# A change to a kernel

A Trainium2 kernel in Tile. Each change is traced through the code before it is run; then its result is given, and at the end why.

## The inputs

From the reference program:

~~~python
D_MODEL = 1024
BATCH = 1
SEQ = 1024
DEPTH = 2
GRID_W = 64
CTX_LEN = 256
N_EVEN = (DEPTH + 1) // 2
N_ODD = DEPTH // 2
EPS = 1e-6
ML_HEADS = 4
ML_DK = 64
ML_DV = 128
ML_CHUNK = 64
SC_WIDTH = D_MODEL // 2
CONV_K = 3
HYB_SIZES = (ML_HEADS * ML_DK, ML_HEADS * ML_DK, ML_HEADS * ML_DV, ML_HEADS * ML_DV, 4 * ML_HEADS, SC_WIDTH, SC_WIDTH, SC_WIDTH)
HYB_IN = sum(HYB_SIZES)
HYB_OUT = ML_HEADS * ML_DV + SC_WIDTH
ATT_HEADS = 16
KV_HEADS = 4
HEAD_DIM = 64
ATT_IN = (ATT_HEADS + 2 * KV_HEADS) * HEAD_DIM
Q_BLOCK = 128
ROPE_THETA = 10000.0
MLP_HIDDEN = 4 * D_MODEL
kernel_name = "hybrid_mlstm_conv_gqa_dit_trunk"
_drawn_inputs = setup_inputs
def setup_inputs(seed: int = 0) -> dict:
    key = jax.random.key(seed)
    ks = jax.random.split(key, 20)
    nrm = lambda k, shape, s: jax.random.normal(k, shape, jnp.float32) * s
    d = D_MODEL
    ig_b = nrm(ks[11], (N_EVEN, 2, ML_HEADS), 0.1)
    fg_b = jnp.linspace(3.0, 6.0, ML_HEADS, dtype=jnp.float32)[None, None, :] + nrm(ks[12], (N_EVEN, 2, ML_HEADS), 0.1)
    return {
        "x": nrm(ks[0], (BATCH, SEQ, d), 1.0),
        "c": nrm(ks[1], (BATCH, d), 1.0),
        "ctx": nrm(ks[2], (BATCH, CTX_LEN, d), 1.0),
        "c_ctx": nrm(ks[3], (d,), 1.0),
        "ada_w": nrm(ks[4], (DEPTH, d, 6 * d), d ** -0.5),
        "ada_b": nrm(ks[5], (DEPTH, 6 * d), 0.02),
        "norm1_g": 1.0 + nrm(ks[6], (DEPTH, d), 0.05),
        "norm2_g": 1.0 + nrm(ks[7], (DEPTH, d), 0.05),
        "mlp_w1": nrm(ks[8], (DEPTH, d, MLP_HIDDEN), d ** -0.5),
        "mlp_w2": nrm(ks[9], (DEPTH, MLP_HIDDEN, d), MLP_HIDDEN ** -0.5),
        "hyb_w_in": nrm(ks[10], (N_EVEN, d, HYB_IN), d ** -0.5),
        "hyb_gate_b": jnp.stack([ig_b, fg_b], axis=2).reshape(N_EVEN, 4 * ML_HEADS),
        "mlstm_norm_g": 1.0 + nrm(ks[13], (N_EVEN, ML_HEADS * ML_DV), 0.05),
        "conv_w": nrm(ks[14], (N_EVEN, CONV_K, SC_WIDTH), CONV_K ** -0.5),
        "hyb_w_out": nrm(ks[15], (N_EVEN, HYB_OUT, d), HYB_OUT ** -0.5),
        "att_w_in": nrm(ks[16], (N_ODD, d, ATT_IN), d ** -0.5),
        "q_norm_g": 1.0 + nrm(ks[17], (N_ODD, HEAD_DIM), 0.05),
        "k_norm_g": 1.0 + nrm(ks[18], (N_ODD, HEAD_DIM), 0.05),
        "att_w_out": nrm(ks[19], (N_ODD, ATT_HEADS * HEAD_DIM, d), (ATT_HEADS * HEAD_DIM) ** -0.5),
    }
def setup_inputs(seed=0):
    import zlib
    import numpy as np
    out = dict(_drawn_inputs(seed))
    spreads = {}
    factors = {'mlstm_norm_g': 6.503, 'q_norm_g': 8.0, 'k_norm_g': 8.0}
    for name, (base, spread) in spreads.items():
        noise = np.random.default_rng([zlib.crc32(name.encode()), seed]).standard_normal(out[name].shape)
        drawn = base * np.exp(spread * noise) if base else spread * noise
        out[name] = __import__('jax').numpy.asarray(drawn.astype(out[name].dtype))
    for name, factor in factors.items():
        out[name] = (out[name] * factor).astype(out[name].dtype)
    return out
~~~

## The kernel

This version passes the check below. Parts that the changes do not touch are left out, as marked.

~~~python
from contextlib import ExitStack
from functools import partial
import numpy as np
import concourse.bass as bass
import concourse.tile as tile
from concourse import mybir
from concourse.masks import make_identity
from concourse._compat import with_exitstack
F32 = mybir.dt.float32
F32R = mybir.dt.float32r
AF = mybir.ActivationFunctionType
ALU = mybir.AluOpType
AX = mybir.AxisListType
PSUM = bass.MemoryType.PSUM
DRAM = bass.MemoryType.DRAM
P = 128
D = 1024
SEQ = 1024
CTX = 256
KT = D // P
TBS = [(0, 512), (512, 512), (1024, 256)]
EPS = 1e-6
NEG = -1.0e30
HIDDEN = 4096
KEYS = SEQ + CTX
NTT = KEYS // P
def rope_tables():
    half = 32
# ... lines 29 to 38 left out
def trunk(ctx, tc, a, out):
    nc = tc.nc
    sp, act, dve, pool, pe = nc.sync, nc.scalar, nc.vector, nc.gpsimd, nc.tensor
    def opened(name, bufs=1, space=None, side=None):
        kw = {"space": space} if space is not None else {}
        if side is not None:
            kw["side"] = side
        return tc.tile_pool(name=name, bufs=bufs, reuse_waits="tile", **kw)
    const = ctx.enter_context(opened("const"))
    act_pool = ctx.enter_context(opened("act", 4))
    raw_pool = ctx.enter_context(opened("raw", 3))
    hl_pool = ctx.enter_context(opened("hl", 8))
    wctx = ExitStack()
    ctx.callback(wctx.close)
    hc_pool = wctx.enter_context(opened("hc", 2))
    dram = ctx.enter_context(opened("dram", 1, DRAM))
# ... lines 55 to 57 left out
    def psum():
        return ps_pool.tile([P, 512], F32, name="ps", tag="ps")
    ident = const.tile([P, P], F32, name="ident")
    make_identity(nc, ident)
    ones_f = const.tile([P, P], F32, name="ones_f")
# ... lines 63 to 71 left out
    def split(hi, lo, src, hi_eng=None, lo_eng=None):
        (hi_eng or act.copy)(out=hi, in_=src)
        (lo_eng or pool).tensor_tensor(out=lo, in0=src, in1=hi.bitcast(F32), op=ALU.subtract)
    def load_raw(src, shape):
        r = raw_pool.tile([P] + shape, F32, name="raw", tag="raw")
        sp.dma_start(out=r, in_=src)
        return r
    def load_split(src, shape, lo_eng=None, r=None):
        r = r or load_raw(src, shape)
        hi = hl_pool.tile([P] + shape, F32R, name="whi", tag="hl")
        lo = hl_pool.tile([P] + shape, F32R, name="wlo", tag="hl")
        split(hi, lo, r, lo_eng=lo_eng)
        return hi, lo
    def kt_view(w, c0, n):
        return w[:, c0:c0 + n].rearrange("(kt p) c -> p kt c", p=P)
# ... lines 87 to 91 left out
    sp.dma_start(out=rows1[0:8, :], in_=vec_rows(a["c"][0]))
    sp.dma_start(out=rows1[8:16, :], in_=vec_rows(a["c_ctx"]))
    sp.dma_start(out=rows1[16:64, :], in_=vec_rows(a["ada_b"][0]))
    sp.dma_start(out=rows1[64:72, :], in_=vec_rows(a["norm1_g"][0]))
    sp.dma_start(out=rows1[72:80, :], in_=vec_rows(a["norm1_g"][1]))
    sp.dma_start(out=rows1[80:88, :], in_=vec_rows(a["norm2_g"][0]))
    sp.dma_start(out=rows1[88:96, :], in_=vec_rows(a["norm2_g"][1]))
    sp.dma_start(out=rows1[96:108, :], in_=a["conv_w"][0].rearrange("k (r p) -> (k r) p", p=P))
    rows2 = pre_pool.tile([48, P], F32, name="rows2")
    sp.dma_start(out=rows2, in_=vec_rows(a["ada_b"][1]))
# ... lines 102 to 117 left out
    n1g = [cols[:, 48:56], cols[:, 56:64]]
    n2g = [cols[:, 64:72], cols[:, 72:80]]
    convw = cols[:, 80:92].rearrange("p (k i) -> p k i", k=3)
    pre.close()
    mod = [const.tile([P, 48, 2], F32, name=f"mod{l}") for l in range(2)]
    def ada_chunks(layer, chunks, tiles, rows_of):
        for ch in chunks:
# ... lines 125 to 139 left out
            dve.tensor_tensor(
                out=mod[layer][:, ch * 4:ch * 4 + 4, :],
                in0=tp[:, 0:8].rearrange("p (i w) -> p i w", w=2),
                in1=ada_bias[layer][:, ch * 4:ch * 4 + 4].unsqueeze(2).broadcast_to([P, 4, 2]),
                op=ALU.add,
            )
            yield
    bigs = [act_pool.tile([P, KT, 512], F32, name="ada", tag="act") for _ in range(4)]
    def quarters():
        big = bigs.pop(0)
        for q in range(4):
            yield big[:, q * 2:q * 2 + 2]
# ... lines 152 to 163 stand in the diff
                        accs.append(p.tile([P, 512], F32, name=f"aacc{w}", tag=f"aacc{w}"))
                    for k in range(2):
                        kt = q * 2 + k
                        c = cvec[:, kt, w:w + 1]
                        if kt == 0:
                            dve.tensor_scalar(out=accs[w], in0=r[:, k, :], scalar1=c, scalar2=None, op0=ALU.mult)
                        else:
                            dve.scalar_tensor_tensor(out=accs[w], in0=r[:, k, :], scalar=c, in1=accs[w], op0=ALU.mult, op1=ALU.add)
                yield
            for w in w_of(ch):
                tp = psum()
# ... lines 175 to 180 left out
    def step(it, n=1):
        for _ in range(n):
            if next(it, "end") == "end":
                return
    def norm_cols(layer, which, g):
        t = const.tile([P, 8, 2], F32, name=f"ng{layer}{which}")
        lo = 8 if which == 1 else 32
        n = 1 if (layer, which) == (1, 2) else 2
        dve.scalar_tensor_tensor(
            out=t[:, :, 0:n], in0=mod[layer][:, lo:lo + 8, 0:n], scalar=1.0,
            in1=g.unsqueeze(2).broadcast_to([P, 8, n]), op0=ALU.add, op1=ALU.mult)
        return t
    def new_xT(p, n=3):
        return [p.tile([P, KT, TBS[b][1]], F32, name=f"xT{b}") for b in range(n)]
    xs = ExitStack()
    x_pool = xs.enter_context(opened("x", 1, side="right"))
    xT = new_xT(x_pool)
    def load_x(tt, raw=False):
        src = a["x"][0][tt * P:(tt + 1) * P, :] if tt < 8 else a["ctx"][0][(tt - 8) * P:(tt - 7) * P, :]
        r = raw_pool.tile([P, D], F32, name="xr", tag="raw") if raw else hl_pool.tile([P, D], F32, name="xr", tag="hl")
        sp.dma_start(out=r, in_=src)
        b, off = tt // 4, (tt % 4) * P
        for half in range(2):
            tp = psum()
            for i in range(4):
                kt = half * 4 + i
                pe.transpose(tp[:, i * P:(i + 1) * P], r[:, kt * P:(kt + 1) * P], ident)
            eng = dve.tensor_copy if half else act.copy
            eng(out=xT[b][:, half * 4:half * 4 + 4, off:off + P], in_=tp.rearrange("p (i t) -> p i t", i=4))
    def new_h(b):
        n = TBS[b][1]
        if b < 2:
# ... lines 213 to 232 stand in the diff
        def stat(self):
            p, n = self.p, self.n
            ss = psum()
            pe.matmul(ss[:, 0:n], ones_r, self.hi, start=True, stop=False)
            pe.matmul(ss[:, 0:n], ones_r, self.lo, start=False, stop=True)
            self.rstd = self.keep([P, n], F32, name="rstd")
            act.activation(out=self.rstd, in_=ss[:, 0:n], func=AF.Ln, scale=1.0 / D, bias=eps_t)
            act.activation(out=self.rstd, in_=self.rstd, func=AF.Exp, scale=-0.5)
        def scaled(self, tiles):
            self.xn = [t[:, k, :] for t in tiles for k in range(4)]
            for kt, t in enumerate(self.xn):
                (dve if kt % 2 else pool).tensor_tensor(out=t, in0=self.xt[:, kt, :], in1=self.rstd, op=ALU.mult)
        def modulate(self, h):
            for kt in range(KT):
                hi, lo = h[0][:, kt, :], h[1][:, kt, :]
                ga, sh = self.g[:, kt, 0:1], self.shift[:, kt, 0:1]
                t = self.p.tile([P, self.n], F32, name="t", tag="t", bufs=2)
                if kt % 2:
                    dve.tensor_scalar(out=t, in0=self.xn[kt], scalar1=ga, scalar2=None, op0=ALU.mult)
                    act.activation(out=hi, in_=t, func=AF.Identity, bias=sh)
                    dve.scalar_tensor_tensor(out=lo, in0=t, scalar=sh, in1=hi.bitcast(F32), op0=ALU.add, op1=ALU.subtract)
                else:
                    act.activation(out=t, in_=self.xn[kt], func=AF.Identity, scale=ga, bias=sh)
                    split(hi, lo, t, lo_eng=dve)
        def apply(self):
# ... lines 258 to 264 stand in the diff
                    act.activation(out=hi[:, kt, :], in_=t, func=AF.Identity, bias=sh)
                    dve.scalar_tensor_tensor(out=lo[:, kt, :], in0=t, scalar=sh, in1=hi[:, kt, :].bitcast(F32), op0=ALU.add, op1=ALU.subtract)
                else:
                    pool.tensor_tensor(out=t, in0=self.xt[:, kt, :], in1=self.rstd, op=ALU.mult)
                    act.activation(out=t, in_=t, func=AF.Identity, scale=ga, bias=sh)
                    split(hi[:, kt, :], lo[:, kt, :], t, hi_eng=dve.tensor_copy if kt % 4 == 1 else None, lo_eng=dve)
            return hi, lo
    def mm3(ps, whi, wlo, hhi, hlo, start=True, stop=True, goes_on=False):
        pe.matmul(ps, whi, hhi, start=start, stop=False, skip_group_check=goes_on)
        pe.matmul(ps, whi, hlo, start=False, stop=False, skip_group_check=goes_on)
        pe.matmul(ps, wlo, hhi, start=False, stop=stop, skip_group_check=goes_on)
    def proj(ps, w, h, n):
        for kt in range(KT):
            mm3(ps[:, 0:n], w[0][:, kt, :], w[1][:, kt, :], h[0][:, kt, :], h[1][:, kt, :], kt == 0, kt == KT - 1)
    def add_gated(xT, b, m, ps, layer, gate):
        n, w = TBS[b][1], 0 if b < 2 else 1
        dve.scalar_tensor_tensor(
            out=xT[b][:, m, :], in0=ps[:, 0:n], scalar=mod[layer][:, gate * 8 + m, w:w + 1],
            in1=xT[b][:, m, :], op0=ALU.mult, op1=ALU.add)
# ... lines 284 to 286 left out
    nctx = ExitStack()
    np_ = nctx.enter_context(opened("nrm", 1, side="right"))
    s1 = mod[0][:, 0:8, :]
    norms = {}
    conv_w = lambda i: [load_split(kt_view(w_in, c0 + i * P, P), [KT, P], lo_eng=dve if i < 2 else None) for c0 in (2064, 2576, 1552)]
    def start(b, tts, keep=None):
        for tt in tts:
            load_x(tt, tt in (4, 5, 6))
        nb = Norm(np_, xT[b], b, None, s1, keep)
        norms[b] = nb
        for kt in range(KT):
            nb.square(kt, pool if b == 2 and kt % 2 == 0 else dve)
    def run_all(it):
        for _ in it:
# ... lines 301 to 307 left out
    norms[0].scaled([hc_pool.tile([P, 4, 512], F32, name="xn", tag="hc") for _ in range(2)])
    wc = conv_w(0)
    run_all(ada_chunks(0, (1, 3), quarters, np_rows))
    g1 = norms[0].g = norm_cols(0, 1, n1g[0])
# ... lines 312 to 358 left out
        norms[b].g = g1
        h[b] = norms[b].apply()
    def first(b, j):
        if (b, j) == (0, 0):
            normed(2)
            start(1, range(4, 8))
        if (b, j) == (2, 0):
            normed(1)
# ... lines 367 to 384 left out
    def park(b, layer):
        t = dram.tile([P, KT, TBS[b][1]], F32, name=f"park{layer}{b}")
        for q in range(4):
            sp.dma_start(out=t[:, 2 * q:2 * q + 2, :], in_=xT[b][:, 2 * q:2 * q + 2, :])
        return t
    def unpark(back, parked, b):
        for q in range(4):
            sp.dma_start(out=back[b][:, 2 * q:2 * q + 2, :], in_=parked[b][:, 2 * q:2 * q + 2, :])
    parked0 = [park(b, 0) for b in range(3)]
# ... lines 394 to 404 left out
    sp.dma_start(out=gbias, in_=a["hyb_gate_b"][0].unsqueeze(0).broadcast_to([P, 16]))
    mg = gt.tile([P, 512], F32, name="mg")
    sp.dma_start(out=mg, in_=a["mlstm_norm_g"][0].unsqueeze(0).broadcast_to([P, 512]))
    def tok_slice(tt):
        return tt // 4, (tt % 4) * P
    def load_cols(w, c0, n, lo_eng=None):
# ... lines 411 to 413 left out
        for kt in range(KT):
# ... lines 415 to 425 left out
    for half in (1, 0):
# ... lines 427 to 457 left out
        for f, src in ((0, ig_all), (1, fg_all)):
# ... lines 459 to 488 left out
        seq = gp([1, 2, 8, NTT], F32, name="seq")
# ... lines 490 to 534 left out
        sp.dma_start(out=u_d, in_=un)
        sp.dma_start(out=a_d, in_=av)
        yield
        gcp = psum()
        for k, src in enumerate((tg, wv, ev)):
# ... lines 540 to 543 left out
    for half in range(2):
# ... lines 545 to 578 left out
    mT.append(hc_pool.tile([P, 2, 4, 256], F32R, name="mT2", tag="hc"))
# ... lines 580 to 588 left out
        sp.dma_start(out=ub, in_=u_d[r0:r0 + 4, :].unsqueeze(0).broadcast_to([P, 4, P]))
# ... lines 590 to 601 left out
            kw = mw.tile([P, 4, 64], F32, name="kw", tag="kw", bufs=3)
# ... lines 603 to 609 left out
        first = tt not in kept
# ... lines 611 to 648 left out
        first = step == 0
# ... lines 650 to 679 left out
        sp.dma_start(out=gso, in_=gso_d[tt].rearrange("p (h v) -> p h v", h=4))
# ... lines 681 to 689 left out
    def turn(tt, ht):
# ... lines 691 to 695 left out
        hi, lo = mT[b][:, 0, :, off:off + P], mT[b][:, 1, :, off:off + P]
        split(hi, lo, tv, lo_eng=dve)
    def mlstm_out(b, m, py):
        n, ms = TBS[b][1], slice(m * P, (m + 1) * P)
        for i in range(4):
            mm3(py[:, 0:n], wm[i][0][:, ms], wm[i][1][:, ms], mT[b][:, 0, i, :], mT[b][:, 1, i, :], i == 0, i == 3)
# ... lines 702 to 704 left out
    sc, done, turned = {}, [], []
    nv = len(visits)
    BACK, FILL, NFILL, WHEN = 2, 19, 2, (1, 5)
    held = []
    for n in range(-3, nv + 3 + BACK):
# ... lines 710 to 720 left out
        if len(turned) > BACK or n > nv + 1 and turned:
            turn(*turned.pop(0))
        if done:
            r = done.pop(0)
            if r is not None:
                combine(*r)
                turned.append(r)
        if 0 <= n < nv:
            ub, _, aq, _ = sc.pop(n)
# ... lines 730 to 841 stand in the diff
            if p not in raws:
# ... lines 843 to 849 stand in the diff
                comb(s2, s1, a11, ALU.subtract)
                ss[p] = s1, s2
                v = s2
            elif i == 5:
                v = ss[p][0]
            elif i == 7:
                v = new()
                comb(v, a11, a21, ALU.subtract)
            elif i == 3:
                v = ss.pop(p)[1]
                comb(v, a12, v, ALU.subtract)
# ... lines 861 to 863 left out
        def products(p, i):
            if i in (1, 2, 5):
                bank = psum()
                if i == 1:
                    X[p] = bank
                elif i == 2:
                    Z[p] = bank
                else:
                    Z[p] = bank
# ... lines 873 to 885 stand in the diff
            act.activation(out=c, in_=c, func=AF.Square)
            return c
        def spill(p, i, t):
            sp.dma_start(out=hid_d[p // GROUP][i, :, p % GROUP, :], in_=t)
        def after(p, i):
            if i == 1:
                us[p, 1] = copied(X[p])
            elif i == 2:
                cs[p, 12] = squared(Z[p], us.pop((p, 1)))
            elif i == 6:
                us[p, 6] = copied(X[p])
            elif i == 5:
                us[p, 5] = copied(Z[p])
            elif i == 7:
                cs[p, 21] = squared(X[p], us.pop((p, 5)))
                spill(p, 2, cs[p, 21])
            elif i == 3:
                cs[p, 11] = squared(Z[p], us.pop((p, 6)))
                spill(p, 1, cs[p, 11])
            else:
# ... lines 906 to 912 stand in the diff
                comb(t2, b22, t1, ALU.subtract)
                spill(p, 6, t2)
                comb(b12, b22, b12, ALU.subtract)
                spill(p, 7, b12)
# ... lines 917 to 923 stand in the diff
        for n in range(LOOK):
            prep(*seq[n])
        late = []
        for n, (p, i) in enumerate(seq):
            if n + LOOK < len(seq):
                prep(*seq[n + LOOK])
            products(p, i)
            if n < len(early):
                late.append((p, i))
                if n + 1 == len(early):
                    begin()
                    for x in late:
                        after(*x)
            else:
# ... lines 938 to 944 stand in the diff
        new = lambda: sp_.tile([P, 512], F32, name="ssum", tag="ssum", bufs=10)
        def load(c):
            raws[c] = [act_pool.tile([P, GROUP, D], F32, name=f"w2{e}", tag="act") for e in "eo"]
            for q in range(GROUP):
                for e in range(2):
                    r0 = (2 * (c * GROUP + q) + e) * P
                    sp.dma_start(out=raws[c][e][:, q, :], in_=w2[r0:r0 + P, :])
        def prep(c, i, q):
            if c not in raws:
# ... lines 954 to 976 left out
            ts[c, i, q] = hl_pair(fetched[c, i, q // 2][:, q % 2], [512])
        X, Z = [None] * 4, [None] * 4
        GOES = {1: (0, 1), 2: (0, 1), 6: (0, 0), 5: (1, 0), 7: (1, 0), 3: (0, 0), 4: (1, 1)}
        def one(c, i, q, j):
            banks = X if i in (1, 6, 7, 4) else Z
            if q == 0 and FIRST[i]:
                banks[j] = psum()
            w, t, js = ws[c, i, q], ts[c, i, q], slice(j * P, (j + 1) * P)
            mm3(banks[j], w[:, 0, js], w[:, 1, js], t[:, 0], t[:, 1], FIRST[i] and q == 0, q == GROUP - 1, True)
# ... lines 986 to 991 stand in the diff
        for n, (c, i, q) in enumerate(items):
            if n + LOOK < len(items):
                prep(*items[n + LOOK])
            last = c == NPAIR // GROUP - 1
            if not (last and i == 4):
                for j in range(4):
                    one(c, i, q, j)
            elif q == GROUP - 1:
# ... lines 1000 to 1041 stand in the diff
        wv.extend(load_cols(a["att_w_in"][0], 1280, 256))
        for tt in (8, 9, 0, 1, 2, 3):
            pv = psum() if tt % 2 == 0 else pv
            half = pv[:, tt % 2 * 256:tt % 2 * 256 + 256]
            proj_tok(half, wv, h1, tt, 256)
            held.append((tt, half))
            if len(held) == LASTV:
                last()
        wk.extend(load_cols(a["att_w_in"][0], 1024, 256))
        for tt in (8, 9, 0, 1, 2, 3):
# ... lines 1052 to 1062 stand in the diff
    kst = [ap_.tile([P, 4, 2, TBS[b][1]], F32R, name=f"kst{b}") for b in range(3)]
    vst = ap_.tile([P, NTT * 4, 3, 64], F32R, name="vst")
    q_d = dram.tile([16, P, SEQ], F32, name="q_d")
    def score(k, qa_, nm, ps, pe, dve):
        i, qt, c = k // 12, k // 3 % 4, k % 3
        kv, n = i % 16 // 4, TBS[c][1]
        pe.matmul(ps[:, 0:n], qa_[:, qt * P:(qt + 1) * P], kst[c][:, kv, 0, :], start=True, stop=True)
        dve.tensor_reduce(out=nm[:, qt, c:c + 1], in_=ps[:, 0:n], axis=AX.X, op=ALU.max, negate=True)
    with opened("rope", 1, side="right") as rp:
        tab = hc_pool.tile([P, 2, 2, 8, 64], F32, name="tab", tag="hc")
        spill = hc_pool.tile([P, 4, 4, P], F32R, name="spill", tag="hc")
# ... lines 1074 to 1090 left out
        def heads(ps, tt, which):
            gq, rc, rs_ = gains[:, which], tab[:, which, 0], tab[:, which, 1]
            pv = ps[:, 0:256].rearrange("p (h d) -> p h d", h=4)
            if tt % 2:
                room = lambda i: rp.tile([P, 4, 64], F32, name="ef"[i], tag="ef"[i], bufs=2)
            else:
                room = lambda i: spill[:, 2 + i, tt // 2 % 2 * 2:tt // 2 % 2 * 2 + 2].rearrange("p a (b d) -> p (a b) d", b=2).bitcast(F32)
# ... lines 1098 to 1137 left out
        late = []
# ... lines 1139 to 1185 left out
        for keep in (2, 1, 0):
# ... lines 1187 to 1195 left out
        def __init__(self, engine):
            self.engine = engine
# ... lines 1198 to 1204 left out
    with opened("s", 3, PSUM) as scp, opened("st", 3, PSUM) as stp, opened("av", 2, PSUM) as avp, \
            opened("prob", 4, side="right") as bp, opened("sm", 4, side="right") as sm:
        blocks = [(b, hd) for b in range(2) for hd in range(16)]
        nb = len(blocks)
# ... lines 1209 to 1213 left out
            nms[i] = sm.tile([P, 4, 3], F32, name="nm", tag="nm")
# ... lines 1215 to 1234 left out
            pf = bp.tile([P, 512], F32, name="pf", tag="pf", bufs=PF)
            act_.activation(out=pf, in_=st, func=AF.Exp)
            pts[i, kt] = pf
        def part(i, kt):
            pf = pts[i, kt]
# ... lines 1240 to 1253 left out
        def finish(i):
            b, hd = blocks[i]
            if hd % 2 == 0:
                ofs[0] = ofs.get(0) or raw_pool.tile([P, 2, 512], F32, name="of", tag="raw")
            of, av = ofs[0], avs.pop(i)
            hs = slice((hd % 2) * 64, (hd % 2) * 64 + 64)
            act_.copy(out=of[hs, 0], in_=av[0:64])
            act_.activation(out=of[hs, 1], in_=av[64:128], func=AF.Ln)
            if hd % 2:
                act_.activation(out=of[:, 1], in_=of[:, 1], func=AF.Exp, scale=-1.0)
                outs.append((k + WAIT, i, of))
        def keep(i, of):
# ... lines 1266 to 1268 left out
        chunks = [(i, kt) for i in range(nb) for kt in range(NTT)]
# ... lines 1270 to 1272 left out
        PF, WAIT = 5, 3
        early = []
        qa[0], qa[1], nms[0] = ahead[:, 0], ahead[:, 1], nm0
        nms[1] = sm.tile([P, 4, 3], F32, name="nm", tag="nm")
# ... lines 1277 to 1307 left out
    ps_pool = ps_ctx.enter_context(opened("ps2", 8, PSUM))
    w_out = a["att_w_out"][0]
    lctx, rctx, x0ctx, x1ctx = ExitStack(), ExitStack(), ExitStack(), ExitStack()
    tbp = lctx.enter_context(opened("tb", 1))
    raw2 = lctx.enter_context(opened("raw2", 3))
    xT = [x1ctx.enter_context(opened("x1b", 1, side="right")).tile([P, KT, 512], F32, name="xT1")]
    np_ = rctx.enter_context(opened("nrm", 1, side="right"))
    xT.insert(0, x0ctx.enter_context(opened("x0b", 1, side="right")).tile([P, KT, 512], F32, name="xT0"))
    unpark(xT, parked1, 0)
    def att_out(b, m, py):
# ... lines 1318 to 1389 stand in the diff
    xT = new_xT(xctx.enter_context(opened("x3", 1)), 2)
    for b in (1, 0):
        unpark(xT, parked2, b)
    sp_ = sctx.enter_context(opened("fc2w", 1, side="right"))
    def put(b, kts=range(KT)):
        for tk in range(b * 4, b * 4 + 4):
            off = tok_slice(tk)[1]
            o = hl_pool.tile([P, 512], F32, name="part", tag="hl")
            tp = psum()
            for i in range(4):
                pe.transpose(tp[:, i * P:(i + 1) * P], xT[b][:, kts[i], off:off + P], ident)
# ... lines 1401 to 1409 stand in the diff
    fast_fc2(1, xT, sp_, hid_d, then)
    sctx.close()
    xctx.close()
    xs.close()
_INS = ['x', 'c', 'ctx', 'c_ctx', 'ada_w', 'ada_b', 'norm1_g', 'norm2_g', 'mlp_w1', 'mlp_w2', 'hyb_w_in', 'hyb_gate_b',
        'mlstm_norm_g', 'conv_w', 'hyb_w_out', 'att_w_in', 'q_norm_g', 'k_norm_g', 'att_w_out']
_OUTS = [((1, SEQ, D), "float32")]
def kernel(**inputs):
    import concourse.bacc as _bacc
# ... lines 1419 to 1421 left out
    arrays, args = {}, {}
    for name, v in [(n, inputs[n]) for n in _INS] + [("rope_c", cos), ("rope_s", sin)]:
        v = np.ascontiguousarray(v)
        arrays[f"in_{name}_dram"] = v
        args[name] = nc.dram_tensor(f"in_{name}_dram", v.shape, mybir.dt.from_np(v.dtype), kind="ExternalInput").ap()
# ... lines 1427 to 1432 left out
~~~

## The check

Each version is built for the chip and then run in the instruction-level simulator with its race detector on. The run must end, and the outputs must be finite and agree with the reference within bounds. A version can fail by a data race, a semaphore race, a deadlock, NaN or inf, wrong values, a read of memory that it has not written, or a refusal by the build. The simulator fills memory that was never written with NaN and refuses most reads of bytes that still belong to an earlier tile. Tile gives a tile its slot at its first write; tiles of one tag take their slots in the order in which the code first writes them, while other ready work may be reordered; a deadlock over slots is found when the kernel is built.

## Change 1, to the kernel above

~~~diff
--- before.py
+++ after.py
@@ -152,12 +152,12 @@
     def raws():
         while True:
             yield raw_pool.tile([P, 2, 512], F32, name="raw", tag="raw")
-    def ada_steps(p, layer, chunks, both):
+    def ada_steps(p, layer, chunks, both, raw_tile=None):
         w_of = lambda ch: (0, 1) if both(ch) else (0,)
         for ch in chunks:
             accs = []
             for q in range(4):
-                r = p.tile([P, 2, 512], F32, name="araw", tag="araw", bufs=2)
+                r = raw_tile() if raw_tile else p.tile([P, 2, 512], F32, name="araw", tag="araw", bufs=2)
                 sp.dma_start(out=r, in_=a["ada_w"][layer][q * 256:(q + 1) * 256, ch * 512:(ch + 1) * 512].rearrange("(kt p) c -> p kt c", p=P))
                 for w in w_of(ch):
                     if q == 0:
@@ -213,20 +213,21 @@
             return tuple(act_pool.tile([P, KT, n], F32R, name=f"h{b}{s}", tag="act") for s in "hl")
         return tuple(hc_pool.tile([P, KT, n], F32R, name=f"h{b}{s}", tag="hc") for s in "hl")
     class Norm:
-        def __init__(self, p, xt, b, g, shift, keep=None):
-            self.p, self.xt, self.b, self.g, self.shift = p, xt, b, g, shift
+        def __init__(self, p, xt, b, g, shift, keep=None, tbufs=2):
+            self.p, self.xt, self.b, self.g, self.shift, self.tbufs, self.done = p, xt, b, g, shift, tbufs, 0
             self.keep = keep or partial(p.tile, tag="rstd")
             self.n = TBS[b][1]
         def square(self, kt, add=dve):
             p, n = self.p, self.n
-            if kt == 0:
+            self.done += 1
+            if self.done == 1:
                 self.acc = p.tile([P, n], F32, name="acc", tag="acc")
                 act.activation(out=self.acc, in_=self.xt[:, kt, :], func=AF.Square)
             else:
                 sq = p.tile([P, n], F32, name="sq", tag="sq", bufs=2)
                 act.activation(out=sq, in_=self.xt[:, kt, :], func=AF.Square)
                 add.tensor_tensor(out=self.acc, in0=self.acc, in1=sq, op=ALU.add)
-            if kt == KT - 1:
+            if self.done == KT:
                 self.hi = p.tile([P, n], F32R, name="ahi", tag="ahi")
                 self.lo = p.tile([P, n], F32R, name="alo", tag="sq", bufs=2)
                 split(self.hi, self.lo, self.acc, hi_eng=dve.tensor_copy, lo_eng=dve)
@@ -258,7 +259,7 @@
             p, n, w = self.p, self.n, 0 if self.b < 2 else 1
             hi, lo = new_h(self.b)
             for kt in range(KT):
-                t = p.tile([P, n], F32, name="t", tag="t", bufs=2)
+                t = p.tile([P, n], F32, name="t", tag="t", bufs=self.tbufs)
                 ga, sh = self.g[:, kt, w:w + 1], self.shift[:, kt, w:w + 1]
                 if kt % 4 == 3:
                     dve.scalar_tensor_tensor(out=t, in0=self.xt[:, kt, :], scalar=ga, in1=self.rstd, op0=ALU.mult, op1=ALU.mult)
@@ -730,112 +731,23 @@
             done.append(outputs(*visits[n], ub, aq))
     assert not done and not turned
     ml.close()
-    x_pool = xs.enter_context(opened("x", 1, side="right"))
-    xT = new_xT(x_pool)
-    for b in range(3):
-        unpark(xT, parked0, b)
-    g2 = norm_cols(0, 2, n2g[0])
-    def project_out(p, bs, emit, xT, layer, g, h):
-        pend = None
-        for b in bs:
-            nb = Norm(p, xT[b], b, g, mod[layer][:, 24:32, :])
-            for m in range(KT):
-                py = held.pop(0) if held and b == 2 else psum()
-                if b < 2:
-                    emit(b, m, py)
-                add_gated(xT, b, m, py, layer, 2)
-                nb.square(m)
-                if m == WHEN[pend is not None and pend.b == 2] and pend is not None:
-                    pend.stat()
-                    h[pend.b] = pend.apply()
-            pend = nb
-        def finish():
-            pend.stat()
-            h[pend.b] = pend.apply()
-        return finish
-    def mlp(layer, h, xT, fp, head, last, first=lambda: None, extra=lambda: None, close=lambda: None, then=None, close_tail=lambda last: last(), done=lambda b: None):
-        w1, w2 = a["mlp_w1"][layer], a["mlp_w2"][layer]
-        nb, nm = len(h), HIDDEN // P
-        wa, wb, hid = {}, {}, {}
-        def fc1(m, b, quick=False):
-            n = TBS[b][1]
-            pf = psum()
-            proj(pf, wa[m], h[b], n)
-            s = fp.tile([P, n], F32, name="s", tag="s", bufs=2)
-            act.activation(out=s, in_=pf[:, 0:n], func=AF.Relu)
-            (dve if quick else pool).tensor_tensor(out=s, in0=s, in1=s, op=ALU.mult)
-            hid[m, b] = [fp.tile([P, n], F32R, name=f"s{x}", tag=f"s{x}", bufs=5) for x in "hl"]
-            split(*hid[m, b], s, lo_eng=dve)
-        def fc2(ms, b, then=lambda j: None):
-            n = TBS[b][1]
-            s_ = [hid.pop((m, b)) for m in ms]
-            for j in range(KT):
-                js = slice(j * P, (j + 1) * P)
-                py = psum()
-                for m, (shi, slo) in zip(ms, s_):
-                    mm3(py[:, 0:n], wb[m][0][:, js], wb[m][1][:, js], shi, slo, m == ms[0], m == ms[-1])
-                add_gated(xT, b, j, py, layer, 5)
-                then(j)
-        def get1(m, lo_eng=None):
-            wa[m] = load_split(kt_view(w1, m * P, P), [KT, P], lo_eng)
-        def get2(m, lo_eng=None):
-            wb[m] = load_split(w2[m * P:(m + 1) * P, :], [D], lo_eng)
-        get1(0)
-        get1(1)
-        get2(0, dve)
-        get2(1)
-        for b in head:
-            fc1(0, b, b == head[-1])
-            if b == head[0]:
-                first()
-            fc1(1, b, b == head[-1])
-            if b == head[-1]:
-                get1(2, dve)
-                fc1(2, head[0])
-            fc2((0, 1), b)
-        for m in range(2, nm - 1):
-            get2(m)
-            get1(m + 1)
-            for b in range(nb):
-                if (m, b) != (2, head[0]):
-                    fc1(m, b)
-                if m > 2:
-                    fc2((m - 1,), b)
-                if b < 2 or m % 8 == 3:
-                    extra()
-        get2(nm - 1)
-        close()
-        fc1(nm - 1, last[0], True)
-        for i, b in enumerate(last):
-            if i + 1 < nb:
-                fc1(nm - 1, last[i + 1], True)
-            after = then(b) if then else lambda j: None
-            def each(j):
-                after(j)
-                if j == 2 and i:
-                    done(last[i - 1])
-            fc2((nm - 2, nm - 1), b, each)
-        close_tail(partial(done, last[-1]))
     ORDER = (1, 2, 6, 5, 7, 3, 4)
     FIRST = {1: True, 2: True, 5: True, 6: False, 7: False, 3: False, 4: False}
     NPAIR = HIDDEN // P // 2
-    GROUP = 4
+    GROUP, CB, SB, UB = 4, 7, (3, 7), (3, 6)
     def comb(out, a_, b_, op, eng=None):
         (eng or dve).tensor_tensor(out=out, in0=a_, in1=b_, op=op)
     def hl_pair(src, n, lo_eng=None):
         w = hl_pool.tile([P, 2] + n, F32R, name="w", tag="hl")
         split(w[:, 0], w[:, 1], src, lo_eng=lo_eng or dve)
         return w
-    def fast_fc1(layer, tb, wp, raw_pools, hid_d, head, begin=lambda: None, extra=lambda: None):
+    def fast_fc1(layer, tb, wp, raw_tile, hid_d, head, begin=lambda: None, extra=lambda: None):
         w1 = a["mlp_w1"][layer]
         raws, ss, ws, X, Z, us, cs = {}, {}, {}, {}, {}, {}, {}
-        count = [0]
         def load(p):
             raws[p] = []
             for k in range(2):
-                rp = raw_pools[count[0] % len(raw_pools)]
-                count[0] += 1
-                r = rp.tile([P, 4, 256], F32, name="raw", tag="raw")
+                r = raw_tile([P, 4, 256])
                 sp.dma_start(out=r, in_=w1[k * 512:(k + 1) * 512, p * 256:(p + 1) * 256].rearrange("(kt p) c -> p kt c", p=P))
                 raws[p].append(r)
         def prep(p, i):
@@ -843,7 +755,7 @@
                 load(p)
             r0, r1 = raws[p]
             a11, a21, a12, a22 = r0[:, :, 0:P], r0[:, :, P:256], r1[:, :, 0:P], r1[:, :, P:256]
-            new = lambda: wp.tile([P, 4, P], F32, name="ssum", tag="ssum", bufs=4)
+            new = lambda: wp.tile([P, 4, P], F32, name="ssum", tag="ssum", bufs=SB[layer])
             if i == 6:
                 s1, s2 = new(), new()
                 comb(s1, a21, a22, ALU.add)
@@ -873,13 +785,13 @@
             bank = X[p] if i in (1, 6, 7, 4) else Z[p]
             w, t = ws.pop((p, i)), tb[i]
             for kt in range(4):
-                mm3(bank, w[:, 0, kt], w[:, 1, kt], t[:, 0, kt], t[:, 1, kt], FIRST[i] and kt == 0, kt == 3, True)
+                mm3(bank, w[:, 0, kt], w[:, 1, kt], t[0][:, kt], t[1][:, kt], FIRST[i] and kt == 0, kt == 3, True)
         def copied(bank):
-            u = wp.tile([P, 512], F32, name="u", tag="u", bufs=3)
+            u = wp.tile([P, 512], F32, name="u", tag="u", bufs=UB[layer])
             act.copy(out=u, in_=bank)
             return u
         def squared(bank, add=None):
-            c = wp.tile([P, 512], F32, name="c", tag="c", bufs=9)
+            c = wp.tile([P, 512], F32, name="c", tag="c", bufs=CB)
             if add is not None:
                 comb(c, bank, add, ALU.add)
             act.activation(out=c, in_=bank if add is None else c, func=AF.Relu)
@@ -906,7 +818,7 @@
                 b11, b12, b21 = (cs.pop((p, n)) for n in (11, 12, 21))
                 b22 = squared(X[p])
                 spill(p, 3, b22)
-                new = lambda: wp.tile([P, 512], F32, name="c", tag="c", bufs=9)
+                new = lambda: wp.tile([P, 512], F32, name="c", tag="c", bufs=CB)
                 t1, t2, t4 = new(), new(), new()
                 comb(t1, b12, b11, ALU.subtract)
                 spill(p, 5, t1)
@@ -917,7 +829,7 @@
                 comb(t4, b21, t2, ALU.subtract)
                 spill(p, 4, t4)
         early = [(p, i) for p in range(head) for i in (1, 2)]
-        seq = early + [(p, i) for p in range(head) for i in ORDER[2:]] + [(p, i) for p in range(head, NPAIR) for i in ORDER]
+        seq = early + [(p, i) for i in ORDER[2:] for p in range(head)] + [(p, i) for p in range(head, NPAIR) for i in ORDER]
         for p in range(head):
             load(p)
         LOOK = 3
@@ -938,7 +850,7 @@
                 after(p, i)
             if i == 4:
                 extra()
-    def fast_fc2(layer, xT, sp_, hid_d, then=lambda b, ks: None):
+    def fast_fc2(layer, xT, sp_, hid_d, then=lambda b, k: None):
         w2 = a["mlp_w2"][layer]
         raws, ss, ws, ts, fetched = {}, {}, {}, {}, {}
         items = [(c, i, q) for c in range(NPAIR // GROUP) for i in ORDER for q in range(GROUP)]
@@ -986,6 +898,8 @@
             if q == GROUP - 1:
                 half, b = GOES[i]
                 add_gated(xT, b, half * 4 + j, banks[j], layer, 5)
+                if c == NPAIR // GROUP - 1 and i in (2, 7, 3, 4):
+                    then(b, half * 4 + j)
         LOOK = 3
         for n in range(LOOK):
             prep(*items[n])
@@ -1000,42 +914,190 @@
                 for j in range(4):
                     for k in range(GROUP):
                         one(c, i, k, j)
-            if last and q == GROUP - 1:
-                if i == 2:
-                    then(1, range(0, 4))
-                elif i == 7:
-                    then(0, range(4, 8))
-                elif i == 3:
-                    then(0, range(0, 4))
-                elif i == 4:
-                    then(1, range(4, 8))
-    h = [None] * 3
-    fctx, nctx, actx = ExitStack(), ExitStack(), ExitStack()
-    fp = fctx.enter_context(opened("mlp", 1, side="right"))
+    class Blocks:
+        def __init__(self, p, g, shift):
+            self.p, self.g, self.shift, self.tb, self.n = p, g, shift, {}, 0
+        def temp(self, p=None):
+            self.n += 1
+            if p is not None and self.n % 3:
+                return p.tile([P, 512], F32, name="t", tag="t", bufs=8)
+            return self.p.tile([P, 512], F32, name="t", tag="t", bufs=4)
+        def scaled(self, nb, kt, p=None):
+            t = self.temp(p)
+            dve.scalar_tensor_tensor(out=t, in0=nb.xt[:, kt, :], scalar=self.g[:, kt, 0:1], in1=nb.rstd, op0=ALU.mult, op1=ALU.mult)
+            return t
+        def moved(self, t, kt):
+            act.activation(out=t, in_=t, func=AF.Identity, bias=self.shift[:, kt, 0:1])
+        def put(self, i, k, t):
+            split(self.tb[i][0][:, k], self.tb[i][1][:, k], t, lo_eng=dve)
+        def pair(self, i, new):
+            t = new([P, 2, 4, 512])
+            self.tb[i] = t[:, 0], t[:, 1]
+        def first(self, nb, new):
+            for i in (1, 2):
+                self.pair(i, new)
+                for k in range(4):
+                    kt = (i - 1) * 4 + k
+                    t = self.scaled(nb, kt)
+                    self.moved(t, kt)
+                    self.put(i, k, t)
+        def second(self, nb, new, new2, room=None):
+            f = lambda ap: ap.bitcast(F32)
+            hi, lo = (f(x) for x in self.tb[1])
+            for i in (6, 5):
+                self.pair(i, new)
+            for i in (7, 3):
+                self.pair(i, new2)
+            late = []
+            def rest(k, t22, t2, t3):
+                comb(t2, t22, t2, ALU.subtract)
+                self.put(5, k, t2)
+                self.put(7, k, t3)
+                self.put(3, k, t22)
+            for k in range(4):
+                t12, t22 = self.scaled(nb, k, room), self.scaled(nb, k + 4, room)
+                self.moved(t12, k)
+                self.moved(t22, k + 4)
+                t3, t2 = t12, self.temp(room)
+                comb(t3, t22, t12, ALU.subtract)
+                comb(t2, t3, hi[:, k], ALU.add)
+                comb(t2, t2, lo[:, k], ALU.add)
+                self.put(6, k, t2)
+                late.append((k, t22, t2, t3))
+                if room is None:
+                    rest(*late.pop())
+            for x in late:
+                rest(*x)
+        def last(self, hi4, lo4, temp):
+            self.tb[4] = hi4, lo4
+            f = lambda ap: ap.bitcast(F32)
+            for k in range(4):
+                t, u = temp(), temp()
+                for o, x in ((t, 0), (u, 1)):
+                    comb(o, f(self.tb[2][x][:, k]), f(self.tb[6][x][:, k]), ALU.subtract)
+                comb(t, t, u, ALU.add)
+                self.put(4, k, t)
+    act_big = lambda shape: act_pool.tile(shape, F32R, name="tb", tag="act")
+    class Later:
+        def tile(self, *args, **kw):
+            return self.p.tile(*args, **kw)
+    class Raws:
+        def __init__(self, pools):
+            self.pools, self.n = pools, 0
+        def __call__(self, shape):
+            self.n += 1
+            return self.pools[self.n % len(self.pools)].tile(shape, F32, name="raw", tag="raw")
+    def x_of(ctx_, b):
+        return ctx_.enter_context(opened(f"x{b}", 1, side="right")).tile([P, KT, TBS[b][1]], F32, name=f"xT{b}")
+    x2ctx, x1ctx, nctx, x0ctx, lctx, actx = (ExitStack() for _ in range(6))
+    g2 = norm_cols(0, 2, n2g[0])
+    shift = mod[0][:, 24:32, :]
+    x2 = x_of(x2ctx, 2)
+    x1 = x_of(x1ctx, 1)
     np_ = nctx.enter_context(opened("nrm", 1, side="right"))
-    fin = project_out(np_, (2, 0, 1), mlstm_out, xT, 0, g2, h)
-    g1 = g2 = ada1 = None
-    norms, h1, parked1 = [None] * 3, [None] * 3, {}
-    def first0():
-        nonlocal ada1
-        fin()
-        nctx.close()
-        ada1 = ada_steps(actx.enter_context(opened("adp", 1, side="right")), 1, range(12), lambda ch: ch < 4)
-    def close0():
-        nonlocal np_, g1, g2
-        step(ada1, 1000)
-        actx.close()
-        g1 = norm_cols(1, 1, n1g[1])
-        g2 = norm_cols(1, 2, n2g[1])
-        np_ = nctx.enter_context(opened("nrm", 1, side="right"))
-    def then0(b):
-        norms[b] = Norm(np_, xT[b], b, g1, mod[1][:, 0:8, :])
-        return norms[b].square
+    xT = [x_of(x0ctx, 0), x1, x2]
+    for b in (2, 0, 1):
+        unpark(xT, parked0, b)
+    nbs = [Norm(np_, xT[b], b, g2, shift, tbufs=4) for b in range(3)]
+    blocks = Blocks(np_, g2, shift)
+    parked2 = {}
+    for b in (2, 0, 1):
+        for m in range(KT):
+            py = held.pop(0) if b == 2 else psum()
+            if b < 2:
+                mlstm_out(b, m, py)
+            add_gated(xT, b, m, py, 0, 2)
+            nbs[b].square(m)
+            if (b, m) == (0, 5):
+                nbs[2].stat()
+                h2 = nbs[2].apply()
+            if (b, m) == (1, 1):
+                nbs[0].stat()
+                blocks.first(nbs[0], act_big)
+                parked2[0] = park(0, 2)
+    nbs[1].stat()
+    x0ctx.close()
+    tbp = lctx.enter_context(opened("tb", 1))
+    blocks.second(nbs[1], act_big, lambda shape: tbp.tile(shape, F32R, name="tb", tag="tb", bufs=2))
+    parked2[1] = park(1, 2)
+    nctx.close()
+    x1ctx.close()
+    raw2 = lctx.enter_context(opened("raw2", 2))
+    raw_tile = Raws((raw_pool, raw2, raw_pool, raw2, raw_pool))
+    ada1 = ada_steps(actx.enter_context(opened("adp", 1, side="right")), 1, range(12), lambda ch: ch < 4, lambda: raw_tile([P, 2, 512]))
+    def ctx_mlp(layer, h, fp, extra):
+        w1, w2 = a["mlp_w1"][layer], a["mlp_w2"][layer]
+        n, nm = CTX, HIDDEN // P
+        wa, wb, hid = {}, {}, {}
+        zero = fp.tile([P, P], F32R, name="zero")
+        act.activation(out=zero, in_=ones_f, func=AF.Copy, scale=0.0)
+        sums = [psum() for _ in range(4)]
+        def get(w, src, shape):
+            r = raw_tile([P] + shape)
+            sp.dma_start(out=r, in_=src)
+            return load_split(None, shape, pool, r)
+        def get1(m):
+            wa[m] = get(w1, kt_view(w1, m * P, P), [KT, P])
+        def get2(m):
+            wb[m] = get(w2, w2[m * P:(m + 1) * P, :], [D])
+        def fc1(m):
+            pf = psum()
+            proj(pf, wa.pop(m), h, n)
+            s = fp.tile([P, n], F32, name="s", tag="s", bufs=2)
+            act.activation(out=s, in_=pf[:, 0:n], func=AF.Relu)
+            act.activation(out=s, in_=s, func=AF.Square)
+            hid[m] = [fp.tile([P, n], F32R, name=f"s{x}", tag=f"s{x}", bufs=4) for x in "hl"]
+            split(*hid[m], s, lo_eng=dve)
+        def fc2(m):
+            shi, slo = hid.pop(m)
+            w = wb.pop(m)
+            for j in range(KT):
+                js = slice(j * P, (j + 1) * P)
+                mm3(sums[j // 2][:, j % 2 * n:(j % 2 + 1) * n], w[0][:, js], w[1][:, js], shi, slo, False, m == nm - 1, True)
+        get1(0)
+        get1(1)
+        for s in sums:
+            pe.matmul(s, zero, h[0][:, 0:2, :].rearrange("p k t -> p (k t)"), start=True, stop=True)
+        for m in range(nm):
+            fc1(m)
+            get2(m)
+            if m:
+                fc2(m - 1)
+            if m + 2 < nm:
+                get1(m + 2)
+            extra(m)
+        fc2(nm - 1)
+        for j in range(KT):
+            add_gated(xT, 2, j, sums[j // 2][:, j % 2 * n:(j % 2 + 1) * n], layer, 5)
+    with opened("ctx", 1, side="right") as fp:
+        ctx_mlp(0, h2, fp, lambda m: step(ada1) if m < 20 else None)
+    hid_d = [dram.tile([8, P, GROUP, 512], F32, name=f"hid0{c}") for c in range(NPAIR // GROUP)]
+    wp = actx.enter_context(opened("fc1w", 1, side="right"))
+    blocks.last(*(hc_pool.tile([P, 4, 512], F32R, name="tb4", tag="hc") for _ in range(2)),
+                lambda: wp.tile([P, 512], F32, name="c", tag="c", bufs=CB))
+    fast_fc1(0, blocks.tb, wp, raw_tile, hid_d, 0, extra=lambda: step(ada1, 3))
+    step(ada1, 1000)
+    actx.close()
+    lctx.close()
+    g1 = norm_cols(1, 1, n1g[1])
+    g2 = norm_cols(1, 2, n2g[1])
+    x3ctx, sctx = ExitStack(), ExitStack()
+    xT = new_xT(x3ctx.enter_context(opened("x3", 1)), 2) + [x2]
+    for b in (1, 0):
+        unpark(xT, parked2, b)
+    sp_ = sctx.enter_context(opened("fc2w", 1, side="right"))
+    np_ = nctx.enter_context(opened("nrm", 1, side="right"))
+    norms = [Norm(np_, xT[b], b, g1, mod[1][:, 0:8, :]) for b in range(3)]
+    h1, parked1 = [None] * 3, {}
     def done0(b):
         norms[b].stat()
         h1[b] = norms[b].apply()
         if b < 2:
             parked1[b] = park(b, 1)
+    def then0(b, k):
+        norms[b].square(k)
+        if norms[b].done == KT and b == 0:
+            done0(0)
     wv, wk, held, held_k = [], [], [], {}
     LASTV = 3
     def first_values(last):
@@ -1052,11 +1114,16 @@
             pk = psum() if tt % 2 == 0 else pk
             held_k[tt] = pk[:, tt % 2 * 256:tt % 2 * 256 + 256]
             proj_tok(held_k[tt], wk, h1, tt, 256)
-    mlp(0, h, xT, fp, (0, 2, 1), (2, 0, 1), first0, lambda: step(ada1), close0, then0, first_values, done0)
+    for k in range(KT):
+        norms[2].square(k)
+    done0(2)
+    fast_fc2(0, xT, sp_, hid_d, then0)
+    first_values(partial(done0, 1))
     h = h1
     nctx.close()
-    fctx.close()
-    xs.close()
+    sctx.close()
+    x2ctx.close()
+    x3ctx.close()
     w_in = a["att_w_in"][0]
     at = ExitStack()
     ap_ = at.enter_context(opened("att", 1, side="right"))
@@ -1318,72 +1385,34 @@
         if (b, m) == (0, 4):
             unpark(xT, parked1, 1)
         proj(py, load_split(kt_view(w_out, m * P, P), [KT, P], dve if early else None, early.pop(0) if early else None), o_t[b], 512)
-    tb = {}
     shift = mod[1][:, 24:32, :]
-    def normed_of(nb, kt, t):
-        pool.tensor_tensor(out=t, in0=nb.xt[:, kt, :], in1=nb.rstd, op=ALU.mult)
-        act.activation(out=t, in_=t, func=AF.Identity, scale=g2[:, kt, 0:1], bias=shift[:, kt, 0:1])
-    def temp():
-        return np_.tile([P, 512], F32, name="t", tag="t", bufs=4)
-    def tokens0(nb):
-        for i in (1, 2):
-            tb[i] = act_pool.tile([P, 2, 4, 512], F32R, name=f"tb{i}", tag="act")
-            for k in range(4):
-                t = temp()
-                normed_of(nb, (i - 1) * 4 + k, t)
-                split(tb[i][:, 0, k], tb[i][:, 1, k], t, lo_eng=dve)
-    def tokens1(nb):
-        for i in (6, 5):
-            tb[i] = act_pool.tile([P, 2, 4, 512], F32R, name=f"tb{i}", tag="act")
-        for i in (7, 3):
-            tb[i] = tbp.tile([P, 2, 4, 512], F32R, name=f"tb{i}")
-        f = lambda ap: ap.bitcast(F32)
-        for k in range(4):
-            t12, t22, t1 = temp(), temp(), temp()
-            normed_of(nb, k, t12)
-            normed_of(nb, k + 4, t22)
-            comb(t1, t12, f(tb[1][:, 0, k]), ALU.subtract)
-            comb(t1, t1, f(tb[1][:, 1, k]), ALU.subtract)
-            comb(t12, t22, t12, ALU.subtract)
-            t2 = temp()
-            comb(t2, t22, t1, ALU.subtract)
-            for i, t in ((6, t2), (5, t1), (7, t12), (3, t22)):
-                split(tb[i][:, 0, k], tb[i][:, 1, k], t, lo_eng=dve)
-    def tokens4(p4, wp):
-        tb[4] = p4.tile([P, 2, 4, 512], F32R, name="tb4")
-        f = lambda ap: ap.bitcast(F32)
-        for k in range(4):
-            t, u = (wp.tile([P, 512], F32, name="c", tag="c", bufs=9) for _ in range(2))
-            comb(t, f(tb[2][:, 0, k]), f(tb[6][:, 0, k]), ALU.subtract)
-            comb(u, f(tb[2][:, 1, k]), f(tb[6][:, 1, k]), ALU.subtract)
-            comb(t, t, u, ALU.add)
-            split(tb[4][:, 0, k], tb[4][:, 1, k], t, lo_eng=dve)
     nbs = [Norm(np_, xT[b], b, g2, shift) for b in range(2)]
+    blocks = Blocks(np_, g2, shift)
+    parked2 = {}
     for b in range(2):
         for m in range(KT):
             py = psum()
             att_out(b, m, py)
             add_gated(xT, b, m, py, 1, 2)
             nbs[b].square(m)
-            if (b, m) == (1, 3):
+            if (b, m) == (1, 1):
                 nbs[0].stat()
-                tokens0(nbs[0])
-                parked2 = {0: park(0, 2)}
+                blocks.first(nbs[0], act_big)
+                parked2[0] = park(0, 3)
     hid_d = [dram.tile([8, P, GROUP, 512], F32, name=f"hid1{c}") for c in range(NPAIR // GROUP)]
-    actx = ExitStack()
-    class Later:
-        def tile(self, *args, **kw):
-            return self.p.tile(*args, **kw)
-    wp = Later()
     nbs[1].stat()
-    tokens1(nbs[1])
-    parked2[1] = park(1, 2)
     x0ctx.close()
+    with opened("room", 1, side="right") as room:
+        blocks.second(nbs[1], act_big, lambda shape: tbp.tile(shape, F32R, name="tb", tag="tb", bufs=2), room)
+    parked2[1] = park(1, 3)
     rctx.close()
     x1ctx.close()
+    actx = ExitStack()
     p4 = actx.enter_context(opened("tb4p", 1, side="right"))
-    wp.p = actx.enter_context(opened("fc1w", 1, side="right"))
-    fast_fc1(1, tb, wp, [raw_pool, raw2], hid_d, 3, begin=lambda: tokens4(p4, wp))
+    wp = actx.enter_context(opened("fc1w", 1, side="right"))
+    t4 = p4.tile([P, 2, 4, 512], F32R, name="tb4")
+    fast_fc1(1, blocks.tb, wp, Raws((raw_pool, raw2)), hid_d, 3,
+             begin=lambda: blocks.last(t4[:, 0], t4[:, 1], lambda: wp.tile([P, 512], F32, name="c", tag="c", bufs=CB)))
     actx.close()
     lctx.close()
     xctx, sctx = ExitStack(), ExitStack()
@@ -1401,9 +1430,10 @@
             (dve.tensor_copy if tk % 2 else act.copy)(out=o, in_=tp)
             sp.dma_start(out=out[0, tk * P:(tk + 1) * P, kts[0] * P:kts[0] * P + 512], in_=o)
     waiting = []
-    def then(b, ks):
-        waiting.append((b, ks))
-        if (b, ks[0]) in ((0, 0), (1, 4)):
+    def then(b, k):
+        if k % 4 == 3:
+            waiting.append((b, range(k - 3, k + 1)))
+        if (b, k) in ((0, 3), (1, 7)):
             for x in waiting:
                 put(*x)
             waiting.clear()
~~~

### Trace

1. Hunks in order.
 - `ada_steps` gains `raw_tile`.
 - `Norm` gains `tbufs` and a `done` counter that replaces the tests on `kt`.
 - The generic `mlp` and `project_out` go.
 - `CB = 7`, `SB = (3, 7)`, `UB = (3, 6)` replace the bufs of tags `c` (9), `ssum` (4) and `u` (3).
 - `fast_fc1` takes `raw_tile`, and `tb[i]` becomes a pair.
 - `seq` for the head pairs becomes i-major.
 - `fast_fc2` calls `then(b, k)` per column.
 - `Blocks`, `Raws`, `x_of` and `ctx_mlp` are new, and layer 0 now uses `fast_fc1`/`fast_fc2`.
 - Layer 1 uses `Blocks`, a `room` pool and `Raws`. `then` collects ranges.

2. `Norm.square`: `done` goes 1..8. At 1 `acc` is first written, and at 8 `ahi` and `alo` are written. Each Norm gets exactly eight calls in the printed loops. In the layer 0 fc2, columns of b = 0 arrive with i = 7 (4..7) and then i = 3 (0..3). Columns of b = 1 arrive with i = 2 (0..3) and i = 4 (4..7). The counter handles that order. Tag `acc` has one slot. Norms 1 and 0 of layer 0 now interleave: i = 2 starts norm 1's `acc`, then i = 7 starts norm 0's.

3. Question: does that interleaving block? `GOES` gives 2:(0,1), 7:(1,0), 3:(0,0), 4:(1,1). Norm 1's `acc` is written at i = 2 and last read at i = 4. Norm 0's `acc` is first written at i = 7, in the same tag `acc` of the same `np_`, opened with bufs 1. `norms = [Norm(np_, ...)]` gives no separate tag. Its first write needs the slot of norm 1's `acc`, which is released only after norm 1's squares 4..7 and its split.

4. Can those be reordered ahead? Norm 1's later squares write `sq` tiles (bufs 2), first written in code order after norm 0's `sq` tiles. Norm 0's `sq` tiles number seven. The activation writing one reads only `xT`, but its `add` needs norm 0's `acc`, which has no slot. So two `sq` tiles of norm 0 fill both slots and never release. Norm 1's `sq` tiles come behind them, norm 1 never finishes, and `acc` stays held. This is a closed cycle: acc(0) waits for acc(1), acc(1) waits for sq(1), sq(1) waits for sq(0), and sq(0) waits for acc(0). No printed line breaks it.

5. Layer 0 setup. Right stack: x2, x1, nrm, x0. Closes run x0, nrm, x1, which is last-in first-out. `tb` and `raw2` are on the left. `held.pop(0)` for b = 2 takes eight entries. The old loop emitted nothing for b = 2 either, so the passing code already needed eight. Six squares of b = 0 precede `nbs[2].stat()` at (0, 5), and `nbs[0].stat()` is at (1, 1). These are the old `WHEN` positions. There add_gated does not wait on the squares, so PE can reach the stat.

6. `ctx_mlp`: four banks get `pe.matmul(s, zero, ..., start=True)` over 512 columns (2 × 256 of `h2`). That sets the written-bits with value 0. Later `mm3(..., False, ...)` accumulates into halves of 256. The Trainium skill's PSUM page has a matmul without the first flag add where the bit is set. Both halves stay intact because no further start touches the bank. `zero` is ones times scale 0.0, finite.

7. `Blocks` algebra: for i = 6, t3 = t22 − t12, then t2 = t3 + hi + lo of block 1, the same as old t22 − (t12 − t11). For i = 5, t22 − t2 = t12 − t11, the same as before. 7 and 3 match. Temporaries with `room is None`: t12, t22, t2 are three of four slots, released after `rest`. With room, twelve temporaries over four k are live until the second loop: `n % 3` sends 8 to room (bufs 8) and 4 to `np_` (bufs 4). In layer 1, `first` drew 8 temps, so n starts at 8. n = 9..20 has multiples of 3 at 9, 12, 15, 18, which is 4. The count is exact.

8. `fast_fc1` in layer 1: head = 3, so `seq` is (0,1)(0,2)(1,1)(1,2)(2,1)(2,2), then i = 6 for p = 0,1,2, then 5, 7, 3, 4. Tag `c` has `CB` = 7. After i = 2: `cs[p, 12]` for three pairs, 3 slots. After i = 7: `cs[p, 21]`, 6 slots. After i = 3, p = 0: `cs[0, 11]`, 7 slots. At p = 1, `cs[1, 11]` needs an eighth.

9. Does one free up? `b11, b12, b21 = (cs.pop((p, n)) ...)` reads them only at i = 4. There `comb(t1, b12, b11, ALU.subtract)` is the last step that needs b11, and `t1` is itself a `c` tile first written after `cs[1, 11]`. So `cs[1, 11]` waits for a release that only later `c` tiles can bring. Nine are live in seven slots, a second closed cycle. The old p-major order held three from early, then added 21 and 11 of one pair plus 22, t1, t2, t4: 9 of 9. Tag `u`: three of `us[p, 6]` and three of `us[p, 5]` fit 6.

10. Layer 0 uses head = 0: 12, 21, 11, 22, t1, t2, t4 are seven in seven slots, fine.

11. Space in layer 1's fc1: act 64K, raw at least 12K, hl at least 32K, tb 32K, raw2 12K, tb4 16K. `fc1w` is 7 × 2K + 6 × 2K + 7 × 2K = 40K. The sum is at least 212992 bytes (208K) plus `const`, whose size is partly left out. The skill's SBUF page puts the usable size at about 208K, so a refusal is a real rival. Whether the constructor changes the scratch stands in left-out lines.

12. Layer 0's fc1: 64+12+32+16+32+8+8+4+26 = about 202K, equal to the old project-out peak of 124+40+24+14 = about 202K. That closes for the printed pools.

13. Weighing: steps 3–4 and 8–9 each give a slot cycle on every schedule, from printed lines alone. The space excess in step 11 depends on unseen lines. The forecast is a deadlock over slots, found at build, with a refusal for space as second choice.

Verdict before the run: it deadlocks (chance of passing: 4 in 100).

### Result

The version was refused by the build.

~~~text
ValueError: Not enough space for pool "fc1w" with 40 kb per partition, max_allocated=0 in MemoryType.SB. There was 35.0625 kb per partition left
  Pool allocated at kernel.py:1412
  line 1460, in kernel: trunk(tc, args, outs[0])
~~~

## Trying a fix

Step 11 found it: `fc1w` asks for 40 kb, and 35.0625 are left beside the other pools and `const`. `head` 2 with `c` 8, `u` 4, `ssum` 5 asks for 34 and cures step 9. Delaying norm 1's squares cures step 4.

~~~diff
--- before.py
+++ after.py
@@ -735,5 +735,5 @@
     FIRST = {1: True, 2: True, 5: True, 6: False, 7: False, 3: False, 4: False}
     NPAIR = HIDDEN // P // 2
-    GROUP, CB, SB, UB = 4, 7, (3, 7), (3, 6)
+    GROUP, CB, SB, UB = 4, (7, 8), (3, 5), (3, 4)
     def comb(out, a_, b_, op, eng=None):
         (eng or dve).tensor_tensor(out=out, in0=a_, in1=b_, op=op)
@@ -792,5 +792,5 @@
             return u
         def squared(bank, add=None):
-            c = wp.tile([P, 512], F32, name="c", tag="c", bufs=CB)
+            c = wp.tile([P, 512], F32, name="c", tag="c", bufs=CB[layer])
             if add is not None:
                 comb(c, bank, add, ALU.add)
@@ -819,5 +819,5 @@
                 b22 = squared(X[p])
                 spill(p, 3, b22)
-                new = lambda: wp.tile([P, 512], F32, name="c", tag="c", bufs=CB)
+                new = lambda: wp.tile([P, 512], F32, name="c", tag="c", bufs=CB[layer])
                 t1, t2, t4 = new(), new(), new()
                 comb(t1, b12, b11, ALU.subtract)
@@ -1075,5 +1075,5 @@
     wp = actx.enter_context(opened("fc1w", 1, side="right"))
     blocks.last(*(hc_pool.tile([P, 4, 512], F32R, name="tb4", tag="hc") for _ in range(2)),
-                lambda: wp.tile([P, 512], F32, name="c", tag="c", bufs=CB))
+                lambda: wp.tile([P, 512], F32, name="c", tag="c", bufs=CB[0]))
     fast_fc1(0, blocks.tb, wp, raw_tile, hid_d, 0, extra=lambda: step(ada1, 3))
     step(ada1, 1000)
@@ -1095,8 +1095,14 @@
         if b < 2:
             parked1[b] = park(b, 1)
+    behind = []
     def then0(b, k):
+        if b == 1 and norms[0].done < KT:
+            behind.append(k)
+            return
         norms[b].square(k)
         if norms[b].done == KT and b == 0:
             done0(0)
+            for x in behind:
+                norms[1].square(x)
     wv, wk, held, held_k = [], [], [], {}
     LASTV = 3
@@ -1412,6 +1418,6 @@
     wp = actx.enter_context(opened("fc1w", 1, side="right"))
     t4 = p4.tile([P, 2, 4, 512], F32R, name="tb4")
-    fast_fc1(1, blocks.tb, wp, Raws((raw_pool, raw2)), hid_d, 3,
-             begin=lambda: blocks.last(t4[:, 0], t4[:, 1], lambda: wp.tile([P, 512], F32, name="c", tag="c", bufs=CB)))
+    fast_fc1(1, blocks.tb, wp, Raws((raw_pool, raw2)), hid_d, 2,
+             begin=lambda: blocks.last(t4[:, 0], t4[:, 1], lambda: wp.tile([P, 512], F32, name="c", tag="c", bufs=CB[1])))
     actx.close()
     lctx.close()
~~~

`fc1w` of layer 1 becomes 17 tiles of 2K, 34 against 35.0625; layer 0 keeps 26. With two head pairs six `c` tiles stand after i = 3, and `b22` and `t1` make eight before `b11` is freed. Four `u` and at most five `ssum` suffice. Norm 1's `acc` now follows norm 0's last use, at no cost in space. The chief risk is a slot cycle in left-out lines of the rewritten layer 0. Chance of passing: 77 in 100.

The patched version passed the check.

The run confirms that the patched version builds and agrees with the reference in the simulator; it was not run on a chip. The patch cures the space refusal. Neither slot cycle was ever reported, so the hunk for norm 1 and the smaller `head` are not shown necessary. They drop the early start of the third pair and put norm 1's first four squares behind norm 0's last use. The count of five `ssum` tiles rests in part on the left-out lines of `prep`; the run bears out only that five suffice.

## Why change 1 failed

A pool takes, for each tag, its bufs times the largest tile, and that sum must fit in what the open pools leave; the refusal gives both figures, 40 kb asked and 35.0625 kb left. Before the change, layer 1's `fc1w` held 9 `c`, 4 `ssum` and 3 `u` tiles, 32 KiB, beside the same pools. `GROUP, CB, SB, UB = 4, 7, (3, 7), (3, 6)` made those sixteen tiles twenty.

On a chip. The build refuses this version, so no program exists and nothing reaches a chip.

The trace in hindsight. Step 11 formed a total of at least 212992 bytes without `const`, then left it open because the size of `const` is "partly left out". Printed lines already give `ident` 512, `ones_f` 512, two `mod` tiles 768 and four `ng` tiles 256 bytes: 2048 more, past the roughly 208 KiB of the skill's SBUF page.

Step 13 ranked slot cycles first, though the total was already at the limit before any byte of `const`. The space refusal is what the build reported.

The two cycles (steps 3–4 and 8–9) follow from the printed lines, but no run reported them; both are likely real. The patched version has neither: norm 1's squares wait until norm 0 is done, and two head pairs need at most eight `c` tiles at once.

To carry over. When a change adds a pool, or raises the bufs or the tile sizes of a pool's tags, near the SBUF limit, add up every open pool in bytes, the printed `const` tiles included, for the time that pool is open. Where that total passes the limit, rank a space refusal ahead of any slot deadlock.
